# A change to a kernel

A Trainium2 kernel in raw Bass. Each change is traced through the code before it is run; then its result is given, and at the end why.

## The inputs

From the reference program:

~~~python
D_MODEL = 1024
BATCH = 1
SEQ = 256
DEPTH = 2
HG_HEADS = 4
HG_DK = 128
HG_DV = 128
HG_F = HG_HEADS * HG_DK
HG_V = HG_HEADS * HG_DV
HG_CHUNK = 64
SB_HEADS = 8
SB_DH = 64
SB_W = SB_HEADS * SB_DH
SB_BLOCK = 128
PEER_HEADS = 8
PEER_NKEYS = 128
PEER_N = PEER_NKEYS * PEER_NKEYS
PEER_DKEY = 128
PEER_TOPK = 16
PEER_TOK_BLOCK = 16
DN_ALPHA = (2.0 * DEPTH) ** 0.25
DN_BETA = (8.0 * DEPTH) ** -0.25
LN_EPS = 1e-5
RMS_EPS = 1e-6
IN_SIZES = (HG_F, HG_F, HG_V, HG_V, SB_W, SB_W, SB_W, D_MODEL, D_MODEL)
IN_WIDTH = sum(IN_SIZES)
IN_SPLITS = tuple(int(s) for s in np.cumsum(IN_SIZES)[:-1])
GRID_W = 64
CTX_LEN = 256
N_MIXERS = 2
N_HEADS = 16
N_KV_HEADS = 4
HEAD_DIM = D_MODEL // N_HEADS
GROUP = N_HEADS // N_KV_HEADS
Q_DIM = N_HEADS * HEAD_DIM
KV_DIM = N_KV_HEADS * HEAD_DIM
WINDOW = 128
BLOCK = 128
ROPE_THETA = 10000.0
ROPE_QUARTER = HEAD_DIM // 4
CONV_WIDTH = 3
D_FF = 2816
N_MOD = 9
NEG_INF = -1e30
HALF_STEP = 0.5
_drawn_inputs = setup_inputs
def setup_inputs(seed=0):
    out = dict(first_inputs(seed))
    for name, value in second_inputs(seed + 1).items():
        if name != "x":
            out[name + "_2"] = value
    return out
def setup_inputs(seed=0):
    import zlib
    import numpy as np
    out = dict(_drawn_inputs(seed))
    spreads = {}
    factors = {'b_ada': 4.563, 'lb_logits': 8.0, 'hg_norm_g': 32.316, 'attn_sink_2': 8.0}
    for name, (base, spread) in spreads.items():
        noise = np.random.default_rng([zlib.crc32(name.encode()), seed]).standard_normal(out[name].shape)
        drawn = base * np.exp(spread * noise) if base else spread * noise
        out[name] = jnp.asarray(drawn.astype(out[name].dtype))
    for name, factor in factors.items():
        out[name] = (out[name] * factor).astype(out[name].dtype)
    return out
~~~

## The kernel

This version passes the check below. Parts that the changes do not touch are left out, as marked.

~~~python
import math
from contextlib import ExitStack
import numpy as np
import concourse.bass as bass
from concourse import mybir
F32 = mybir.dt.float32
U32 = mybir.dt.uint32
F32R = mybir.dt.float32r
ALU = mybir.AluOpType
ACT = mybir.ActivationFunctionType
AX_X = mybir.AxisListType.X
P = 128
D = 1024
KC = D // P
SEQ = 256
# ... lines 16 to 22 left out
SB_DH = 64
PEER_HEADS = 8
TOPK = 16
# ... lines 26 to 34 left out
QUARTERS = 4
# ... lines 36 to 45 left out
        self.sem = sem
        self.base = 0
    def at(self, k):
        return self.base + k
class Steps:
    def __init__(self, eng, count):
        self.eng, self.count, self.n = eng, count, count.base
    def tick(self, ins):
        ins.then_inc(self.count.sem, 1)
        self.n += 1
        self.count.base = self.n
    def wait(self):
        self.eng.wait_ge(self.count.sem, self.n)
    def link(self, ins):
        self.tick(ins)
        self.wait()
# ... lines 62 to 85 left out
        self.source, self.split, self.first, self.index = source, split, first, index
# ... lines 87 to 90 left out
class WeightStream:
# ... lines 92 to 97 left out
    def add(self, name, n, chunks, cols, source, split=True):
        assert n >= 2
        first = sum(g.n for g in self.groups)
        index = sum(g.n for g in self.groups if g.split == split)
        self.groups.append(Group(name, n, chunks, cols, source, split, first, index))
    def begin(self, name):
        assert self.group().name == name, (name, self.group().name)
    def end(self):
        self.now += 1
    def group(self, after=0):
        at = self.now + after
# ... lines 109 to 121 left out
        at = g.starts(2 * half)
        return self.raw[:, 2 * parity + half, (c0 - at) * g.cols:(c1 - at) * g.cols]
    def load(self, sp, at, t, parity):
        g = self.groups[at]
        for half in range(2):
# ... lines 127 to 129 left out
            elif at > 0:
                before = self.groups[at - 1]
                self.wait_raw_free(sp, before, before.n + t - 2, half)
            dst = self.raw_part(g, parity, half, c0, c1).rearrange("p (c n) -> p c n", n=g.cols)
            sp.dma_start(dst, g.source(t, c0, c1)).then_inc(self.landed[2 * parity + half], 32)
    def feed(self, sp, f=0, n=None):
# ... lines 136 to 159 left out
    def split_hi(self, act, tile, quarters=range(QUARTERS)):
# ... lines 161 to 163 left out
        for k in quarters:
# ... lines 165 to 167 left out
            act.activation(self.hi[:, k, 0:g.chunks[k] * g.cols],
                           self.raw_part(g, parity, k // 2, g.starts(k), g.starts(k + 1)),
                           ACT.Copy).then_inc(self.hi_made.sem, 1)
    def split_lo(self, dve, tile, quarters=range(QUARTERS)):
        if tile is None:
            return
        g, t, parity, _ = tile
# ... lines 175 to 183 left out
        parity, at = g.place(j, turn)
# ... lines 185 to 196 left out
    def section_done(self, mm):
        mm.then_inc(self.used.sem if self.group().split else self.whole_used.sem, 1)
def columns(w, cols):
    if isinstance(cols, range):
        first, step = cols.start // 512, cols.step // 512
# ... lines 202 to 213 left out
def _build(nc, ctx, a, out):
    def sb(name, shape, dt=F32):
        return ctx.enter_context(nc.sbuf_tensor(name, shape, dt))
    def signal(name):
        return Signal(ctx.enter_context(nc.semaphore(name)))
# ... lines 219 to 224 left out
    hT_hi = sb("hT_hi", [P, KC, SEQ], F32R)
    hT_lo = sb("hT_lo", [P, KC, SEQ], F32R)
    hT = (hT_hi, hT_lo)
    ident = sb("ident", [P, P])
    tri = sb("tri", [P, P])
    before = sb("before", [P, P])
# ... lines 231 to 234 left out
    vcol = sb("vcol", [P, 4, P])
# ... lines 236 to 247 left out
    ps = ctx.enter_context(nc.psum_tensor("ps", [P, 4, 1024], F32))
    arena, parts, side = None, None, None
# ... lines 250 to 252 left out
    def begin_parts(name, size, dt=F32R, side_size=0):
# ... lines 254 to 256 left out
        if side_size:
            side = inner.enter_context(nc.sbuf_tensor(f"side_{name}", [P, side_size], F32))
        parts = None
        if size:
            parts = inner.enter_context(nc.sbuf_tensor(f"parts_{name}", [P, size], dt))
    def begin_stretch(name, arena_size, parts_size, side_size=0):
        nonlocal arena
        inner.close()
        outer.close()
        arena = outer.enter_context(nc.sbuf_tensor(f"arena_{name}", [P, arena_size], F32))
        begin_parts(name, parts_size, F32R, side_size)
    def carve(*shapes, of=None):
        whole = arena if of is None else of
        at, out_ = 0, []
# ... lines 271 to 285 left out
    unit_free = [signal(f"unit_free_{u}") for u in range(2)]
    vec_step = signal("vec_step")
# ... lines 288 to 292 left out
    vec_ready = signal("vec_ready")
    act_ready = signal("act_ready")
# ... lines 295 to 297 left out
    row_landed = [signal(f"rows_landed_{s}") for s in range(GR)]
    row_used = signal("row_used")
    turned = signal("turned")
    masked = signal("masked")
    expd = signal("exponentials_made")
    normalised = signal("normalised")
    summed = signal("summed")
# ... lines 305 to 310 stand in the diff
    y_rooted = signal("y_rooted")
    x_added = signal("x_added")
    x_rooted = signal("x_rooted")
    x_normed = signal("x_normed")
    pair_turned = signal("pair_turned")
    pair_modulated = signal("pair_modulated")
    pair_split = signal("pair_split")
# ... lines 318 to 323 left out
    weights = WeightStream(raw, w_hi, w_lo, halves_landed, hi_made, lo_made, used, whole_used)
# ... lines 325 to 332 left out
    def add_block_1(l):
# ... lines 334 to 341 left out
        up = [w("w_up_a", l), w("w_up_b", l)]
# ... lines 343 to 346 left out
    def add_ffn(name, l, k, split=True):
# ... lines 348 to 352 left out
    def add_conv(name, split=True):
# ... lines 354 to 359 left out
        at = MOD_BESIDE * l
# ... lines 361 to 381 left out
    V_BMOD = 0
    V_LB, V_HGG = 0, 8
    V_NG, V_CW = 16, 112
    with nc.Block(no_gpsimd_drain=True) as block:
        @block.sync
        def _(sp):
            def small(dst, src):
                sp.dma_start(dst, src).then_inc(loaded.sem, 16)
# ... lines 390 to 415 left out
        def _(pe):
            pe.wait_ge(loaded.sem, loaded.base)
            for g, n in enumerate(group_rows):
                pe.transpose(ps[:, 0, g * P:g * P + n], vrows[0:n, g, :], ident[0:n, 0:n]) \
                    .then_inc(pe_done.sem, 1)
        @block.scalar
        def _(act):
            act.wait_ge(vec_ready.sem, vec_ready.at(1))
            for k, at in enumerate((V_C, V_C2, V_CCTX)):
                ins = act.activation(cond[:, :, k], vcol[:, 0, at:at + 8], ACT.Silu)
            ins.then_inc(act_ready.sem, 1)
        @block.vector
        def _(dve):
# ... lines 429 to 432 left out
            for g, n in enumerate(group_rows):
                ins = dve.tensor_copy(vcol[:, g, 0:n], ps[:, 0, g * P:g * P + n])
                if g < 3:
                    v.tick(ins)
            ins.then_inc(vec_ready.sem, 1)
# ... lines 438 to 441 left out
            for u in range(2):
                dve.memset(stat[:, u:u + 1], 0.0).then_inc(unit_free[u].sem, 1)
# ... lines 444 to 452 left out
        def _(act):
            s = Steps(act, act_step)
            s.link(act.activation(lbcol[:, 1, 0, :], lbcol[:, 1, 0, :], ACT.Sigmoid, scale=-1.0))
        @block.vector
        def _(dve):
            dve.wait_ge(act_step.sem, act_step.base)
            for l in range(DEPTH):
                dve.tensor_scalar(lbcol[:, l, 1, :], lbcol[:, l, 0, :], -1.0, 1.0,
                                  ALU.mult, ALU.add)
    def unit_wait(eng, j, turn):
        eng.wait_ge(unit_free[j].sem, turn + unit_free[j].at(1))
    def units_used(n):
        for u in range(2):
            unit_free[u].base += (n + 1 - u) // 2
# ... lines 467 to 476 left out
    def project_features(pe, t, bank, x_parts, j=None, turn=None, arrive=None):
# ... lines 478 to 481 left out
        for start, n, parts in weights.sections(pe, t, j, turn):
# ... lines 483 to 491 left out
    def project_tokens(pe, t, place, x_parts, chunk0=0, opens=True, closes=True, arrive=None):
        g = weights.group()
        last = sum(g.chunks) - 1
        for start, n, parts in weights.sections(pe, t, t % 2, t // 2):
# ... lines 496 to 505 left out
    def blocks_of(unit):
        return lambda b: ps[:, unit, b * SEQ:(b + 1) * SEQ]
    def tiles_of(unit, width=512):
        return lambda m: ps[:, unit, m * 512:m * 512 + width]
    def split_ahead(act=None, dve=None, tile=None, quarters=range(QUARTERS)):
        if not weights.group().split:
            return
        if act is not None:
            weights.split_hi(act, weights.next_tile(*tile), quarters)
        if dve is not None:
            weights.split_lo(dve, weights.next_tile(*tile), quarters)
    HI_EARLY, LO_EARLY = 3, 2
    def product_wait(eng, t):
        weights.wait_product(eng, t)
# ... lines 520 to 526 left out
    def ada_modulation(l):
        n = ADA_FIRST
        dst, bias = adacol[:, l, :], vcol[:, 0, V_BADA + 48 * l:V_BADA + 48 * (l + 1)]
# ... lines 530 to 532 left out
        with nc.Block(no_gpsimd_drain=True) as block:
            @block.sync
            def _(sp):
                weights.feed(sp)
            @block.tensor
            def _(pe):
# ... lines 539 to 544 left out
                def tile(t, j, turn):
                    unit_wait(pe, j, turn)
# ... lines 547 to 555 left out
            def _(act):
                def tile(t, j, turn):
                    product_wait(act, t)
                    act.copy(row[:, j, :], ps[:, j, 0:512]).then_inc(mod_rows.sem, 1)
                with_last(n, act, tile)
                weights.split_hi(act, ahead)
            @block.vector
            def _(dve):
                def tile(t, j, turn):
                    if j == 1:
                        for back in (1, 0):
# ... lines 567 to 569 left out
                            dve.tensor_tensor(dst[:, at], ps[:, 1 - back, 512:516], bias[:, at],
                                              ALU.add).then_inc(unit_free[1 - back].sem, 1)
# ... lines 572 to 577 left out
    def modulated_features(src, scale, shift, full, gain=None):
# ... lines 579 to 638 left out
    def context_norm(scale, shift, gain, full, experts, heads):
        normed = y_tok
        with nc.Block(no_gpsimd_drain=True) as block:
# ... lines 642 to 651 left out
            def _(act):
# ... lines 653 to 659 left out
                for t in range(TT):
                    act.activation(normed[:, t, :], z_tok[:, t, :], ACT.Copy,
                                   scale=stat[:, 4 + t:5 + t]).then_inc(act_ready.sem, 1)
# ... lines 663 to 688 left out
    def input_projection(l, qa, sg, km, ia, ga, qb, kb, vb):
# ... lines 690 to 693 left out
        with nc.Block(no_gpsimd_drain=True) as block:
            @block.sync
            def _(sp):
                weights.feed(sp)
# ... lines 698 to 719 left out
            def _(dve):
                for t in range(n):
# ... lines 722 to 730 left out
                    else:
                        dst = flat.get(t, tokens.get(t)).rearrange("p h t -> p (h t)")
# ... lines 733 to 740 left out
            def _(sp):
                weights.feed(sp)
            @block.tensor
            def _(pe):
                for t in range(4):
                    unit_wait(pe, t % 2, t // 2)
                    project_features(pe, t, blocks_of(t % 2), hT)
            @block.scalar
            def _(act):
                for t in range(4):
                    split_ahead(act=act, tile=(t, t % 2, t // 2))
                    product_wait(act, t)
                    g = gates[:, t * 4:(t + 1) * 4, :].rearrange("p b t -> p (b t)")
                    act.activation(g, ps[:, t % 2, :], ACT.Sigmoid).then_inc(unit_free[t % 2].sem, 1)
            @block.vector
            def _(dve):
                for t in range(4):
                    split_ahead(dve=dve, tile=(t, t % 2, t // 2))
# ... lines 759 to 766 left out
            def _(sp):
                beside.feed(sp)
# ... lines 769 to 930 left out
        scale = 1.0 / math.sqrt(SB_DH)
# ... lines 932 to 943 left out
                def _(sp):
                    beside.feed(sp)
# ... lines 946 to 1034 left out
            def _(sp):
                weights.feed(sp)
            @block.tensor
            def _(pe):
                for k, src in enumerate((oaT, obT)):
                    project_features(pe, k, lambda b, k=k: ps[:, 2 * k + b // 4,
                                                              b % 4 * SEQ:(b % 4 + 1) * SEQ], src)
            @block.scalar
            def _(act):
                for t in range(2):
                    split_ahead(act=act, tile=(t, t, 0))
                act.wait_ge(vec_ready.sem, vec_ready.at(1))
                act.activation(hT_hi[:], gates[:, 0:KC, :], ACT.Copy).then_inc(act_ready.sem, 1)
# ... lines 1048 to 1094 left out
            def _(sp):
                load_rows(sp, l, 0)
                weights.feed(sp)
            @block.tensor
            def _(pe):
                broadcast_row(pe, lambda c: adacol[:, l, 16 + c:17 + c], 2).then_inc(pe_done.sem, 1)
                for t in range(2):
                    project_tokens(pe, t, tiles_of(t), hT)
# ... lines 1103 to 1130 left out
            def _(sp):
                for half in range(2):
                    sp.dma_start(keys[:, :, half * 64:(half + 1) * 64],
                                 a["sub_keys"][l, half].rearrange("h n d -> n h d")) \
                      .then_inc(loaded.sem, 16)
                weights.feed(sp)
# ... lines 1137 to 1241 left out
        def feed(self, sp):
            weights.feed(sp, self.first, self.first + self.tiles)
        def end_phase(self):
            self.first += self.tiles
            for signal_ in (mod_rows, mod_turned, mod_copied):
                signal_.base += self.tiles
            if self.first == weights.group().n:
                weights.end()
# ... lines 1250 to 1295 left out
            def _(sp):
                weights.feed(sp)
            @block.tensor
            def _(pe):
                mod_tensor(pe)
            @block.scalar
            def _(act):
                for t in range(TT):
                    mod_scalar(act, t * (pairs // 2), pairs if t else pairs // 2)
                    act.wait_ge(vec_ready.sem, vec_ready.at(t + 1))
                    act.activation(gate[:, t], gate[:, t], ACT.Exp).then_inc(act_ready.sem, 1)
# ... lines 1307 to 1373 left out
    HEADS = 2 * TT * PEER_HEADS
    EXPERT_UNIT = 2
    class Experts:
# ... lines 1377 to 1410 left out
        def use(self, dve, head, first, last, turn=0):
# ... lines 1412 to 1438 left out
        def end_phase(self, heads):
            self.done += heads
        def alone(self, heads):
            with nc.Block(no_gpsimd_drain=True) as block:
                fetching(block, self, heads)
                @block.vector
                def _(dve):
                    head = 0
# ... lines 1447 to 1458 left out
                def _(act):
                    act.activation(self.acts, self.acts, ACT.Gelu).then_inc(act_ready.sem, 1)
                @block.vector
                def _(dve):
                    v = Steps(dve, vec_step)
                    dve.wait_ge(act_ready.sem, act_ready.at(1))
                    v.link(dve.tensor_tensor(self.acts, self.acts,
                                             self.gate.rearrange("p t h k -> p (t h k)"), ALU.mult))
            act_ready.base += 1
        def end(self):
# ... lines 1469 to 1477 left out
            def _(gp):
                experts.fetch(gp, heads)
    def peer_end(l, y):
        ahead = weights.first_tile(weights.group())
        with nc.Block(no_gpsimd_drain=True) as block:
            @block.sync
            def _(sp):
                load_rows(sp, l, 1)
            @block.tensor
            def _(pe):
                broadcast_row(pe, lambda c: adacol[:, l, 40 + c:41 + c], 3).then_inc(pe_done.sem, 1)
            @block.scalar
            def _(act):
                act.wait_ge(pe_done.sem, pe_done.at(1))
                act.copy(rows[:, 0, :], ps[:, 3, :]).then_inc(act_ready.sem, 1)
                act.wait_ge(vec_ready.sem, vec_ready.at(1))
                act.activation(stat[:, 6:8], stat[:, 4:6], ACT.Sqrt).then_inc(act_ready.sem, 1)
                weights.split_hi(act, ahead)
            @block.vector
            def _(dve):
# ... lines 1498 to 1501 left out
                pieces = [(t, k * 512, last[t][:, k * 512:(k + 1) * 512])
# ... lines 1503 to 1513 left out
            def _(sp):
                weights.feed(sp)
            fetching(block, experts, heads)
            @block.tensor
            def _(pe):
                def tile(t, j, turn):
                    unit_wait(pe, j, turn)
                    project_features(pe, t, blocks_of(j), h, j, turn)
                in_pairs(11, pe, tile)
# ... lines 1523 to 1545 left out
    def token_gate_up(block, name, hff, silu, prod, entry):
        weights.begin(f"gu_{name}")
        @block.sync
        def _(sp):
            weights.feed(sp)
        arrive, row_kept = entry(block)
        @block.tensor
        def _(pe):
            def tile(t, j, turn):
                unit_wait(pe, j, turn)
# ... lines 1556 to 1561 left out
        def _(act):
            def tile(t, j, turn):
                split_ahead(act=act, tile=(t, j, turn))
                product_wait(act, t)
                unit_wait(act, j, turn)
# ... lines 1567 to 1570 left out
        def _(dve):
            v = Steps(dve, vec_step)
            start = v.n
            def tile(t, j, turn):
# ... lines 1575 to 1577 left out
                dve.tensor_tensor(prod[:, j, :], silu[:, j, :], ps[:, j, 512:1024],
                                  ALU.mult).then_inc(unit_free[j].sem, 1)
                dve.wait_ge(unit_free[j].sem, turn + unit_free[j].at(2))
                v.n = start + t
                v.link(dve.tensor_copy(hff[0][:, at], prod[:, j, :]))
                dve.tensor_tensor(hff[1][:, at], prod[:, j, :], hff[0][:, at].bitcast(F32),
                                  ALU.subtract).then_inc(hidden_made.sem, 1)
# ... lines 1585 to 1596 left out
    def squares(act, g, width):
        act.wait_ge(unit_free[g % 2].sem, unit_free[g % 2].at(2 + g // 2))
# ... lines 1599 to 1601 left out
    def token_norm(parts_y, scale, shift, gain, full, gate):
        normed = y_tok
        def register(block):
            split_first = weights.first_tile(weights.group()) if parts_y else None
            @block.tensor
            def _(pe):
# ... lines 1608 to 1616 left out
                for pair in range(KC // 2):
                    if pair % 2 == 0:
                        pe.wait_ge(x_normed.sem, x_normed.at(2 + pair // 2))
# ... lines 1620 to 1623 left out
            def _(act):
# ... lines 1625 to 1628 left out
                for t in range(TT):
# ... lines 1630 to 1633 left out
                    act.activation(stat[:, 10 + t:11 + t], stat[:, 8 + t:9 + t], ACT.Sqrt,
                                   bias=eps[:], scale=1.0 / D).then_inc(x_rooted.sem, 1)
                act.wait_ge(cols_ready.sem, cols_ready.at(1))
                for pair in range(KC // 2):
                    act.wait_ge(pair_turned.sem, pair_turned.at(pair + 1))
                    for c in (2 * pair, 2 * pair + 1):
                        ins = act.activation(full[:, c, :],
                                             ps[:, 2 + c // 4, c % 4 * SEQ:(c % 4 + 1) * SEQ],
                                             ACT.Identity, bias=shift(c), scale=scol[:, c:c + 1])
                    ins.then_inc(pair_modulated.sem, 1)
                act.wait_ge(gate_row_made.sem, gate_row_made.at(1))
                act.copy(rows[:, 0, :], ps[:, 1, :]).then_inc(gate_row_kept.sem, 1)
            @block.vector
            def _(dve):
# ... lines 1648 to 1664 left out
                for pair in range(KC // 2):
                    dve.wait_ge(pair_modulated.sem, pair_modulated.at(pair + 1))
                    at = slice(2 * pair, 2 * pair + 2)
                    v.link(dve.tensor_copy(hT_hi[:, at, :], full[:, at, :]))
                    dve.tensor_tensor(hT_lo[:, at, :], full[:, at, :], hT_hi[:, at, :].bitcast(F32),
                                      ALU.subtract).then_inc(pair_split.sem, 1)
                weights.split_lo(dve, split_first, range(LO_EARLY, QUARTERS))
            split_base, kept_base = pair_split.base, gate_row_kept.base
# ... lines 1673 to 1682 left out
            def arrive(pe, pair):
                pe.wait_ge(pair_split.sem, split_base + pair + 1)
            def row_kept(pe):
                pe.wait_ge(gate_row_kept.sem, kept_base + 1)
# ... lines 1687 to 1708 left out
    def keep_gated(dve, u, g, width):
        cols = slice(g * width, (g + 1) * width)
        for t in (1, 0):
            if t == 0:
                dve.wait_ge(y_squared.sem, y_squared.at(TT * g + 1))
            dve.tensor_tensor(y_tok[:, t, cols], ps[:, u, t * 512:t * 512 + width],
                              rows[:, 0, cols], ALU.mult).then_inc(y_gated.sem, 1)
    def keep_squares(act, u, g, width):
# ... lines 1717 to 1724 left out
    def down(name, hff, experts, heads, row):
        weights.begin(f"down_{name}")
        width = 256
        def copy_group(act, t):
            g = t // 2
            product_wait(act, t)
            src = ps[:, g % 2, :].rearrange("p (t n) -> p t n", t=TT)[:, :, 0:width]
            act.copy(y_tok[:, :, g * width:(g + 1) * width], src).then_inc(unit_free[g % 2].sem, 1)
        parts = [h.rearrange("p (c t) -> p c t", t=SEQ) for h in hff]
        with nc.Block(no_gpsimd_drain=True) as block:
            @block.sync
            def _(sp):
                weights.feed(sp)
            fetching(block, experts, heads)
            @block.tensor
            def _(pe):
                gate_row(pe)
                for t in range(8):
                    g, half = t // 2, t % 2
                    if half == 0:
                        unit_wait(pe, g % 2, g // 2)
# ... lines 1746 to 1748 left out
            def _(act):
                for t in range(8):
                    split_ahead(act=act, tile=(t, t % 2, t // 2))
                    if t % 2:
                        copy_group(act, t)
                        squares(act, t // 2, width)
            @block.vector
            def _(dve):
                gate_columns(dve, *row)
                for t in range(8):
                    split_ahead(dve=dve, tile=(t, t % 2, t // 2))
                    if t // 2 < heads:
                        experts.use(dve, t // 2, 8 * (t % 2), 8 * (t % 2) + 8)
# ... lines 1762 to 1766 left out
    def token_down(block, name, hff):
        weights.begin(f"down_{name}")
        width = 256
        parts = [h.rearrange("p (c t) -> p c t", t=SEQ) for h in hff]
# ... lines 1771 to 1773 left out
        def _(sp):
            weights.feed(sp)
# ... lines 1776 to 1787 left out
        def _(act):
            load_root_table(act)
            for t in range(8):
                split_ahead(act=act, tile=(t, t % 2, t // 2),
                            quarters=range(HI_EARLY if t == last else QUARTERS))
                if t % 2:
                    product_wait(act, t)
                    keep_squares(act, 2 + t // 2 % 2, t // 2, width)
        @block.vector
        def _(dve):
            for t in range(8):
                split_ahead(dve=dve, tile=(t, t % 2, t // 2),
                            quarters=range(LO_EARLY if t == last else QUARTERS))
                if t % 2:
                    product_wait(dve, t)
# ... lines 1803 to 1806 left out
    def project_out(name, h, experts, heads, row):
        weights.begin(name)
        def copy_tile(act, t):
            product_wait(act, t)
            act.copy(y_tok[:, :, t * 512:(t + 1) * 512],
                     ps[:, t, :].rearrange("p (t n) -> p t n", t=TT)).then_inc(unit_free[t].sem, 1)
        with nc.Block(no_gpsimd_drain=True) as block:
            @block.sync
            def _(sp):
                weights.feed(sp)
            fetching(block, experts, heads)
            @block.tensor
            def _(pe):
                gate_row(pe)
                for t in range(2):
                    unit_wait(pe, t, 0)
                    project_tokens(pe, t, tiles_of(t), h)
            @block.scalar
            def _(act):
                for t in range(2):
                    split_ahead(act=act, tile=(t, t, 0))
                    copy_tile(act, t)
                    squares(act, t, 512)
            @block.vector
            def _(dve):
                gate_columns(dve, *row)
                for t in range(2):
                    split_ahead(dve=dve, tile=(t, t, 0))
                    experts.use(dve, 0, 8 * t, 8 * t + 8)
        experts.end_phase(heads)
        gate_columns_made.base += 1
# ... lines 1838 to 1844 stand in the diff
            weights.feed(sp)
# ... lines 1846 to 1865 stand in the diff
    def context_add(parts_y, experts, heads):
        with nc.Block(no_gpsimd_drain=True) as block:
            fetching(block, experts, heads)
            @block.scalar
            def _(act):
                act.wait_ge(vec_ready.sem, vec_ready.at(1))
                act.activation(stat[:, 2:4], stat[:, 0:2], ACT.Sqrt, bias=eps[:], scale=1.0 / D) \
                   .then_inc(act_ready.sem, 1)
            @block.vector
            def _(dve):
                v = Steps(dve, vec_step)
# ... lines 1877 to 1880 left out
                for t in range(TT):
# ... lines 1882 to 1884 left out
                    v.tick(dve.tensor_tensor(z_tok[:, t, :], z_tok[:, t, :], y_tok[:, t, :], ALU.add))
                for head in range(heads):
                    experts.use(dve, head, 0, TOPK)
        experts.end_phase(heads)
# ... lines 1889 to 1893 left out
            def _(act):
                root_of_sums(act)
            @block.vector
            def _(dve):
                sum_squares(dve, parts_y)
                add_scaled(dve, Steps(dve, vec_step))
            @block.sync
            def _(sp):
                for t in range(TT):
                    sp.wait_ge(x_added.sem, x_added.at(t + 1))
                    sp.dma_start(out[0, t * P:(t + 1) * P, :], x_tok[:, t, :]) \
                      .then_inc(stored.sem, 16)
                sp.wait_ge(stored.sem, 16 * TT)
        sums_done()
    def mod_cols(l, k, s):
        return modcol[:, l, k * KC:(k + 1) * KC, s]
    def gain_cols(l, k):
        at = V_NG + (l * 6 + k) * KC
        return vcol[:, 3, at:at + KC]
    def context_norm_in(l, k, gain, full, experts, heads):
        context_norm(mod_cols(l, k + 1, 1), lambda c: modcol[:, l, k * KC + c, 1:2],
                     gain_cols(l, gain), full, experts, heads)
    def enter(parts_y, l, k, gain, weight):
        (full,) = carve((KC, SEQ))
        return token_norm(parts_y, mod_cols(l, k + 1, 0), lambda c: modcol[:, l, k * KC + c, 0:1],
                          gain_cols(l, gain), full,
                          (mod_cols(l, k + 2, 0), gain_cols(l, gain + 1), weight))
    def ffn(name, parts_y, l, k, gain):
        begin_stretch(f"ffn_{name}", 2048, 2 * D_FF * TT)
        hff = carve((D_FF * TT,), (D_FF * TT,), of=parts)
        silu, prod = carve((2, 512), (2, 512))
        with nc.Block(no_gpsimd_drain=True) as block:
            token_gate_up(block, name, hff, silu, prod, enter(parts_y, l, k, gain, 0.5))
            token_down(block, name, hff)
        return 4
    def context_ffn(name, l, k, gain, experts, heads):
        h, hff = carve((KC, SEQ), (D_FF * TT,), of=parts)
        silu = rows[:, 0, :].rearrange("p (u n) -> p u n", u=2)
        context_norm_in(l, k, gain, h, experts, heads[0])
# ... lines 1933 to 1967 stand in the diff
                v = Steps(dve, vec_step)
# ... lines 1969 to 2042 stand in the diff
        context_add(2, experts, 1)
    def rotate(dve, v, t, heads, out_, src, cos, sin, tmp):
        s5 = src.rearrange("p h (a two q) -> p h a two q", a=2, two=2)
        o5 = out_.rearrange("p h (a two q) -> p h a two q", a=2, two=2)
        t4 = tmp.rearrange("p (h a q) -> p h a q", a=2, q=16)
        shape = [P, heads, 2, 16]
        c4 = cos[:, t].unsqueeze(1).to_broadcast(shape)
        n4 = sin[:, t].unsqueeze(1).to_broadcast(shape)
        for half, op in ((0, ALU.subtract), (1, ALU.add)):
# ... lines 2052 to 2055 left out
    def context_keys(h, kz, vz, kzT, experts, heads):
        weights.begin("kv_z")
        with nc.Block(no_gpsimd_drain=True) as block:
            @block.sync
            def _(sp):
                weights.feed(sp)
            fetching(block, experts, heads)
            @block.tensor
            def _(pe):
                for t in range(2):
                    project_tokens(pe, t, tiles_of(3 * t, 256), (h,))
# ... lines 2067 to 2073 left out
            def _(act):
                for t in range(2):
                    split_ahead(act=act, tile=(t, t, 0))
            @block.vector
            def _(dve):
# ... lines 2079 to 2081 left out
                product_wait(dve, 1)
# ... lines 2083 to 2094 left out
    def copy_keys(dve, v, dst, head0, src):
# ... lines 2096 to 2102 left out
        v.wait()
    def queries_and_keys(qk, rot, vx, qkT, cos, sin, tmp, entry):
        heads = NQ + 2 * NKV
        weights.begin("qkv")
        with nc.Block(no_gpsimd_drain=True) as block:
            @block.sync
            def _(sp):
                sp.dma_start(cos, a["k_cos"]).then_inc(loaded.sem, 16)
                sp.dma_start(sin, a["k_sin"]).then_inc(loaded.sem, 16)
                weights.feed(sp)
            arrive, row_kept = entry(block)
# ... lines 2114 to 2128 left out
            def _(act):
                for k in range(2):
                    split_ahead(act=act, tile=(k, k, 0))
                    product_wait(act, k)
                    for t in range(TT):
                        ins = act.activation(qk[:, t, 8 * k:8 * k + 8, :],
# ... lines 2135 to 2137 left out
                ins.then_inc(act_ready.sem, 1)
# ... lines 2139 to 2143 left out
            def _(dve):
# ... lines 2145 to 2147 left out
                product_wait(dve, 2)
                src = ps[:, 2, :].rearrange("p (t n) -> p t n", t=TT)
# ... lines 2150 to 2161 left out
    def window_attention(qkT, kzT, vx, vz, s, pT, band, sink):
        with nc.Block(no_gpsimd_drain=True) as block:
            @block.sync
            def _(sp):
                sp.dma_start(band, a["k_band"]).then_inc(loaded.sem, 16)
                sp.dma_start(sink, a["attn_sink_2"].to_broadcast([P, NQ])).then_inc(loaded.sem, 16)
            @block.tensor
            def _(pe):
# ... lines 2170 to 2185 left out
                for h in range(NQ):
# ... lines 2187 to 2198 left out
                    dst = ps[64 * (h % 2):64 * (h % 2) + 64, 3,
# ... lines 2200 to 2263 left out
        for signal_ in (vec_ready, act_ready, masked, normalised, expd):
# ... lines 2265 to 2267 left out
    for l in range(DEPTH):
# ... lines 2269 to 2280 left out
        at = 4 * ADA_FIRST
# ... lines 2282 to 2296 left out
        _, gates = carve((4096,), (2 * KC, SEQ))
# ... lines 2298 to 2322 left out
        experts = Experts(l, hf_tok, flat_index, gate, grow, acts, small)
# ... lines 2324 to 2327 left out
        else:
            context_ffn("z10", 1, 0, 0, experts, (1, 5, 3, 1))
            h, kz = carve((KC, SEQ), (TT, 2 * NKV, HD), of=parts)
# ... lines 2331 to 2335 left out
        experts.end()
# ... lines 2337 to 2339 left out
    left = ffn("x01", left, 0, 6, 4)
    left = ffn("x10", left, 1, 0, 0)
    begin_stretch("attention", 14336, 0)
    entry = enter(left, 1, 3, 2, 1.0)
    _, qk, rot, vx, qkT, cos, sin, tmp = carve((2048,), (TT, 24, HD), (TT, 24, HD), (TT, 256),
                                               (12, SEQ), (TT, 2, 16), (TT, 2, 16), (24 * 32,))
    queries_and_keys(qk, rot, vx, qkT, cos, sin, tmp, entry)
# ... lines 2347 to 2353 stand in the diff
    s, t = i[:, None], i[None, :]
    levels = [s == t] + [(s // (2 * m) == t // (2 * m)) & (s % (2 * m) < m) & (t % (2 * m) >= m)
                         for m in LEVELS]
    tok = np.arange(SEQ)
    grid_w, quarter = 64, HD // 4
    freq = (np.float32(10000.0) ** (-np.arange(quarter, dtype=np.float32) / np.float32(quarter)))
    ang = np.stack([(tok // grid_w).astype(np.float32)[:, None] * freq,
                    (tok % grid_w).astype(np.float32)[:, None] * freq], axis=1)
# ... lines 2362 to 2367 left out
    return {
# ... lines 2369 to 2373 left out
        "k_iota16": np.tile(np.arange(TOPK, dtype=f), (P, 1)),
# ... lines 2375 to 2415 left out
~~~

## The check

Each version is built for the chip and then run in the instruction-level simulator with its race detector on. The run must end, and the outputs must be finite and agree with the reference within bounds. A version can fail by a data race, a semaphore race, a deadlock, NaN or inf, wrong values, a read of memory that it has not written, or a refusal by the build. The simulator fills memory that was never written with NaN and refuses most reads of bytes that still belong to an earlier tile.

## Change 1, to the kernel above

~~~diff
--- before.py
+++ after.py
@@ -305,6 +305,11 @@
     dots_kept = signal("dots_kept")
     tile_in_psum = signal("tile_in_psum")
     hidden_made = signal("hidden_made")
+    conv_gated = signal("conv_gated")
+    conv_tapped = signal("conv_tapped")
+    conv_mixed = signal("conv_mixed")
+    conv_rounded = signal("conv_rounded")
+    conv_split = signal("conv_split")
     y_squared = signal("y_squared")
     y_gated = signal("y_gated")
     y_summed = signal("y_summed")
@@ -1838,7 +1843,7 @@
         pe_done.base += 1
         units_used(2)
         weights.end()
-    def token_out(block, name):
+    def token_out(block, name, h, ready=None):
         weights.begin(name)
         @block.sync
         def _(sp):
@@ -1846,20 +1851,20 @@
         @block.tensor
         def _(pe):
             for t in range(2):
-                project_tokens(pe, t, tiles_of(t), hT)
+                project_tokens(pe, t, tiles_of(2 + t), h, arrive=None if t else ready)
         @block.scalar
         def _(act):
             load_root_table(act)
             for t in range(2):
                 split_ahead(act=act, tile=(t, t, 0), quarters=range(HI_EARLY if t else QUARTERS))
                 product_wait(act, t)
-                keep_squares(act, t, t, 512)
+                keep_squares(act, 2 + t, t, 512)
         @block.vector
         def _(dve):
             for t in range(2):
                 split_ahead(dve=dve, tile=(t, t, 0), quarters=range(LO_EARLY if t else QUARTERS))
                 product_wait(dve, t)
-                keep_gated(dve, t, t, 512)
+                keep_gated(dve, 2 + t, t, 512)
         y_squared.base += 2 * TT
         y_gated.base += 2 * TT
         weights.end()
@@ -1933,35 +1938,29 @@
         gate_up(name, (h,), (hff,), silu, experts, heads[1])
         down(name, (hff,), experts, heads[2], (mod_cols(l, k + 2, 1), gain_cols(l, gain + 1), 0.5))
         context_add(4, experts, heads[3])
-    def conv_projection(name, h, b_gate, u, up, experts=None, heads=0, entry=None):
-        weights.begin(f"conv_{name}")
+    def conv_tap(k, c):
+        if k == 2:
+            return vcol[:, 1, 72 + c:73 + c]
+        at = V_CW + k * KC + c
+        return vcol[:, 3, at:at + 1]
+    def conv_projection(h, b_gate, u, up, experts, heads):
+        weights.begin("conv_z")
         with nc.Block(no_gpsimd_drain=True) as block:
             @block.sync
             def _(sp):
                 weights.feed(sp)
             fetching(block, experts, heads)
-            arrive, row_kept = entry(block) if entry else (None, None)
             @block.tensor
             def _(pe):
                 for t in range(6):
                     unit_wait(pe, t % 2, t // 2)
-                    if entry and t == 1:
-                        row_kept(pe)
-                    project_features(pe, t, blocks_of(t % 2), h, arrive=None if t else arrive)
+                    project_features(pe, t, blocks_of(t % 2), h)
             @block.scalar
             def _(act):
-                for t in range(6):
-                    split_ahead(act=act, tile=(t, t % 2, t // 2))
-                    if t < 2 and experts is not None:
-                        product_wait(act, t)
-                        act.copy(b_gate[:, 4 * t:4 * t + 4, :],
-                                 ps[:, t % 2, :].rearrange("p (b t) -> p b t", t=SEQ)) \
-                           .then_inc(unit_free[t % 2].sem, 1)
-                    if t not in (2, 3):
-                        continue
+                for t in range(4):
                     product_wait(act, t)
-                    act.copy(u[:, 4 * (t - 2):4 * (t - 1), :],
-                             ps[:, t % 2, :].rearrange("p (b t) -> p b t", t=SEQ)) \
+                    dst = b_gate[:, 4 * t:4 * t + 4, :] if t < 2 else u[:, 4 * (t - 2):4 * (t - 1), :]
+                    act.copy(dst, ps[:, t % 2, :].rearrange("p (b t) -> p b t", t=SEQ)) \
                        .then_inc(unit_free[t % 2].sem, 1)
             @block.vector
             def _(dve):
@@ -1969,74 +1968,151 @@
                 v.tick(dve.memset(up[:, :, 0:1], 0.0))
                 v.tick(dve.memset(up[:, :, SEQ + 1:SEQ + 2], 0.0))
                 for t in range(6):
-                    split_ahead(dve=dve, tile=(t, t % 2, t // 2))
                     if t // 2 < heads:
                         experts.use(dve, t // 2, 8 * (t % 2), 8 * (t % 2) + 8)
-                    if t in (2, 3) or t < 2 and experts is not None:
+                    if t < 4:
                         continue
                     product_wait(dve, t)
-                    src = ps[:, t % 2, :].rearrange("p (b t) -> p b t", t=SEQ)
-                    if t < 2:
-                        dve.tensor_copy(b_gate[:, 4 * t:4 * t + 4, :], src).then_inc(unit_free[t % 2].sem, 1)
-                    else:
-                        at = slice(4 * (t - 4), 4 * (t - 3))
-                        dve.tensor_tensor(up[:, at, 1:SEQ + 1], u[:, at, :], src, ALU.mult) \
-                           .then_inc(unit_free[t % 2].sem, 1)
-        if experts is not None:
-            experts.end_phase(heads)
+                    at = slice(4 * (t - 4), 4 * (t - 3))
+                    dve.tensor_tensor(up[:, at, 1:SEQ + 1], u[:, at, :],
+                                      ps[:, t % 2, :].rearrange("p (b t) -> p b t", t=SEQ),
+                                      ALU.mult).then_inc(unit_free[t % 2].sem, 1)
+        experts.end_phase(heads)
         units_used(6)
         weights.end()
-    def conv_taps(b_gate, up, y, h=None, experts=None, heads=0):
+    def conv_taps(b_gate, up, y, h, experts, heads):
         with nc.Block(no_gpsimd_drain=True) as block:
             fetching(block, experts, heads)
             @block.vector
             def _(dve):
                 v = Steps(dve, vec_step)
-                def tap(k, c):
-                    if k == 2:
-                        return vcol[:, 1, 72 + c:73 + c]
-                    at = V_CW + k * KC + c
-                    return vcol[:, 3, at:at + 1]
                 for c in range(KC):
-                    v.tick(dve.tensor_scalar(y[:, c, :], up[:, c, 0:SEQ], tap(0, c), None, ALU.mult))
+                    v.tick(dve.tensor_scalar(y[:, c, :], up[:, c, 0:SEQ], conv_tap(0, c), None,
+                                             ALU.mult))
                 for k in (1, 2):
                     v.wait()
                     for c in range(KC):
                         v.tick(dve.scalar_tensor_tensor(
-                            out=y[:, c, :], in0=up[:, c, k:k + SEQ], scalar=tap(k, c), in1=y[:, c, :],
-                            op0=ALU.mult, op1=ALU.add))
+                            out=y[:, c, :], in0=up[:, c, k:k + SEQ], scalar=conv_tap(k, c),
+                            in1=y[:, c, :], op0=ALU.mult, op1=ALU.add))
                 v.wait()
-                if h is not None:
-                    v.tick(dve.tensor_tensor(h, y, b_gate, ALU.mult))
-                    for head in range(heads):
-                        experts.use(dve, head, 0, TOPK)
-                    return
-                dve.tensor_tensor(y, y, b_gate, ALU.mult).then_inc(vec_ready.sem, 1)
-                dve.wait_ge(act_ready.sem, act_ready.at(1))
-                v.tick(dve.tensor_tensor(hT_lo[:], y, hT_hi[:].bitcast(F32), ALU.subtract))
-            if h is None:
-                @block.scalar
-                def _(act):
-                    act.wait_ge(vec_ready.sem, vec_ready.at(1))
-                    act.activation(hT_hi[:], y, ACT.Copy).then_inc(act_ready.sem, 1)
-        if experts is not None:
-            experts.end_phase(heads)
-        if h is None:
-            vec_ready.base += 1
-            act_ready.base += 1
+                v.tick(dve.tensor_tensor(h, y, b_gate, ALU.mult))
+                for head in range(heads):
+                    experts.use(dve, head, 0, TOPK)
+        experts.end_phase(heads)
+    def token_conv(block, b_gate, u, up, y, yT, entry):
+        weights.begin("conv_x")
+        pieces = (slice(0, 4), slice(4, 6), slice(6, 8))
+        FIRST = 4
+        @block.sync
+        def _(sp):
+            weights.feed(sp)
+        arrive, row_kept = entry(block)
+        @block.tensor
+        def _(pe):
+            for t in range(6):
+                unit_wait(pe, t % 2, t // 2)
+                if t == 1:
+                    row_kept(pe)
+                project_features(pe, t, blocks_of(t % 2), hT, arrive=None if t else arrive)
+        @block.scalar
+        def _(act):
+            def first_tap(n):
+                act.wait_ge(conv_gated.sem, conv_gated.at(n + 1))
+                for c in range(pieces[n].start, pieces[n].stop):
+                    ins = act.activation(y[:, c, :], up[:, c, 0:SEQ], ACT.Copy, scale=conv_tap(0, c))
+                ins.then_inc(conv_tapped.sem, 1)
+            def round_(n):
+                act.wait_ge(conv_mixed.sem, conv_mixed.at(n + 1))
+                act.activation(yT[0][:, pieces[n], :], y[:, pieces[n], :], ACT.Copy) \
+                   .then_inc(conv_rounded.sem, 1)
+            for t in range(5):
+                split_ahead(act=act, tile=(t, t % 2, t // 2))
+                if t in (2, 3):
+                    product_wait(act, t)
+                    act.copy(u[:, 4 * (t - 2):4 * (t - 1), :],
+                             ps[:, t % 2, :].rearrange("p (b t) -> p b t", t=SEQ)) \
+                       .then_inc(unit_free[t % 2].sem, 1)
+            first_tap(0)
+            split_ahead(act=act, tile=(5, 1, 2), quarters=(0, 1))
+            round_(0)
+            split_ahead(act=act, tile=(5, 1, 2), quarters=(2, 3))
+            first_tap(1)
+            first_tap(2)
+            round_(1)
+            round_(2)
+        @block.vector
+        def _(dve):
+            v = Steps(dve, vec_step)
+            def gate_in(n, t):
+                at, first = pieces[n], 4 * (t - 4)
+                src = ps[:, t % 2, (at.start - first) * SEQ:(at.stop - first) * SEQ]
+                return dve.tensor_tensor(up[:, at, 1:SEQ + 1], u[:, at, :],
+                                         src.rearrange("p (b t) -> p b t", t=SEQ), ALU.mult)
+            def mix(n):
+                at = pieces[n]
+                dve.wait_ge(conv_tapped.sem, conv_tapped.at(n + 1))
+                for k in (1, 2):
+                    for c in range(at.start, at.stop):
+                        v.tick(dve.scalar_tensor_tensor(
+                            out=y[:, c, :], in0=up[:, c, k:k + SEQ], scalar=conv_tap(k, c),
+                            in1=y[:, c, :], op0=ALU.mult, op1=ALU.add))
+                    v.wait()
+                dve.tensor_tensor(y[:, at, :], y[:, at, :], b_gate[:, at, :], ALU.mult) \
+                   .then_inc(conv_mixed.sem, 1)
+            def split(n):
+                at = pieces[n]
+                dve.wait_ge(conv_rounded.sem, conv_rounded.at(n + 1))
+                dve.tensor_tensor(yT[1][:, at, :], y[:, at, :], yT[0][:, at, :].bitcast(F32),
+                                  ALU.subtract).then_inc(conv_split.sem, 1 if n else 2)
+            v.tick(dve.memset(up[:, :, 0:1], 0.0))
+            v.tick(dve.memset(up[:, :, SEQ + 1:SEQ + 2], 0.0))
+            for t in range(4):
+                split_ahead(dve=dve, tile=(t, t % 2, t // 2))
+                if t < 2:
+                    product_wait(dve, t)
+                    dve.tensor_copy(b_gate[:, 4 * t:4 * t + 4, :],
+                                    ps[:, t % 2, :].rearrange("p (b t) -> p b t", t=SEQ)) \
+                       .then_inc(unit_free[t % 2].sem, 1)
+            split_ahead(dve=dve, tile=(4, 0, 2), quarters=(0, 1, 2))
+            product_wait(dve, 4)
+            v.wait()
+            gate_in(0, 4).then_inc(conv_gated.sem, 1)
+            split_ahead(dve=dve, tile=(4, 0, 2), quarters=(3,))
+            mix(0)
+            split_ahead(dve=dve, tile=(5, 1, 2), quarters=(0, 1))
+            split(0)
+            split_ahead(dve=dve, tile=(5, 1, 2), quarters=(2,))
+            product_wait(dve, 5)
+            gate_in(1, 5).then_inc(conv_gated.sem, 1)
+            gate_in(2, 5).then_inc(conv_gated.sem, 1)
+            mix(1)
+            split_ahead(dve=dve, tile=(5, 1, 2), quarters=(3,))
+            split(1)
+            mix(2)
+            split(2)
+        split_base = conv_split.base
+        units_used(6)
+        for signal_ in (conv_gated, conv_tapped, conv_mixed, conv_rounded):
+            signal_.base += len(pieces)
+        conv_split.base += FIRST
+        weights.end()
+        def ready(pe, pair):
+            pe.wait_ge(conv_split.sem, split_base + pair + 1)
+        return ready
     def conv(before):
-        begin_stretch("conv_x", 8208, 0)
+        begin_stretch("conv_x", 8208, 2 * KC * SEQ)
         b_gate, u, up, y = carve((KC, SEQ), (KC, SEQ), (KC, SEQ + 2), (KC, SEQ))
-        conv_projection("x", hT, b_gate, u, up, entry=enter(before, 0, 3, 2, 1.0))
-        conv_taps(b_gate, up, y)
+        yT = carve((KC, SEQ), (KC, SEQ), of=parts)
         with nc.Block(no_gpsimd_drain=True) as block:
-            token_out(block, "convout_x")
+            ready = token_conv(block, b_gate, u, up, y, yT, enter(before, 0, 3, 2, 1.0))
+            token_out(block, "convout_x", yT, ready)
         return 2
     def context_conv(experts):
         h, b_gate, up = carve((KC, SEQ), (KC, SEQ), (KC, SEQ + 2), of=parts)
         u = rows[:, 1:3, :].rearrange("p k (c t) -> p (k c) t", t=SEQ)
         context_norm_in(0, 3, 2, h, experts, 1)
-        conv_projection("z", (h,), b_gate, u, up, experts, 3)
+        conv_projection((h,), b_gate, u, up, experts, 3)
         conv_taps(b_gate, up, u, h, experts, 1)
         project_out("convout_z", (h,), experts, 1, (mod_cols(0, 5, 1), gain_cols(0, 3), 1.0))
         experts.weigh()
@@ -2347,7 +2423,7 @@
     _, scores, pT, band, sink = carve((2048,), (3, TT, 512), (4, SEQ), (TT, 512), (NQ,))
     window_attention(qkT, context_kT[:], vx, context_v[:], scores, pT, band, sink)
     with nc.Block(no_gpsimd_drain=True) as block:
-        token_out(block, "attn_o")
+        token_out(block, "attn_o", hT)
     finish(ffn("x11", 2, 1, 6, 4))
 def constants():
     i = np.arange(P)
~~~

### Trace

1. Hunks in order.
   - Five semaphores are added: `conv_gated`, `conv_tapped`, `conv_mixed`, `conv_rounded`, `conv_split`.
   - `token_out` takes `h` and `ready`. Its two products move from PSUM units 0 and 1 to units 2 and 3, and the keepers follow.
   - `conv_projection` becomes context-only: ACT copies tiles 0 to 3, DVE multiplies tiles 4 and 5, and the `split_ahead` calls go. `conv_taps` becomes context-only too, and `conv_tap` is lifted out.
   - `token_conv` is new. It uses units 0 and 1 for six tiles, the arena buffers `b_gate`, `u`, `up`, `y`, and `yT` in `parts`. It touches `unit_free`, the five new semaphores and the weight splits.
   - `conv` asks for `2 * KC * SEQ` of parts and runs everything in one block. `attn_o` passes `hT`.

2. Space and shapes. The conv arena is 8208 fp32, and parts is 4096 elements, so 12304 elements or 49216 bytes. The `ffn` stretch already takes 2048 + 11264 = 13312 elements, plus whatever the omitted lines keep. The new stretch is smaller. `carve` gives two (KC, SEQ) pieces, the same shape as `hT_hi` and `hT_lo`, in `F32R`. The parts size is used exactly.

3. PSUM units. Does `token_out` tile 0 write unit 2 while `token_norm` still reads it? ACT reads `ps[:, 2 + c // 4, ...]` and then increments `pair_modulated`; DVE waits for that and later increments `pair_split`. PE waits on `pair_split` through `arrive` in conv tile 0, so all four pairs are read before PE reaches tile 5, let alone `token_out`. DVE reads units 0 and 1 for gating while PE writes units 2 and 3, which are different banks. The gate row in `ps[:, 1, :]` is kept before tile 1 by `row_kept(pe)`.

4. `u`, `up` and `b_gate`. ACT writes `u[:, 0:4]` at t=2 and `u[:, 4:8]` at t=3. DVE's `gate_in(0, 4)` reads `u[:, 0:4]` after `product_wait(dve, 4)`, and PE issued tile 4 only after `unit_wait(pe, 0, 2)`. With base b that wait needs b+3: value b+1 on entry, one from t=0 on DVE, one from t=2 on ACT. So u's first half is complete. Tile 5 does the same through unit 1 and t=3. The same chain puts both `b_gate` copies before `mix`. The edge columns of `up` come from two ticked memsets, and `v.wait()` stands before `gate_in(0, 4)`, which then releases ACT through `conv_gated`. `full` from `enter` lies over the start of the arena, where `b_gate` is, but its last reader precedes the last `pair_split`, so product 0 orders the overwrite.

5. The tap handshake, piece 0: `gate_in` raises `conv_gated` to 1, ACT writes `y[:, 0:4]` and raises `conv_tapped` to 1, and `mix(0)` runs k=1, waits, k=2, waits, multiplies and raises `conv_mixed`. `round_(0)` writes `yT[0]` and `split(0)` writes `yT[1]`, adding 2 to `conv_split`. ACT's `first_tap` increments only on its last activation, and the queue is strict FIFO; completion of the earlier ones rests on in-order execution through that pipeline. Pieces 1 and 2 add 1 each, total 4, equal to `FIRST`. `ready` asks for pair+1: pairs 0 and 1 are chunks 0 to 3, pair 2 is chunks 4 and 5, pair 3 is chunks 6 and 7. Every pair matches. The four three-piece semaphores each get three increments and `len(pieces)` is 3.

6. Can ACT and DVE block each other inside `token_conv`? ACT finishes all hi quarters of the tile after 4 before `first_tap(0)`, so DVE's lo quarters 0 to 2 and then 3 can proceed. ACT gives hi quarters 0 and 1 of the tile after 5 before `round_(0)`; DVE does `mix(0)`, those two lo quarters, then `split(0)`. ACT's quarters 2 and 3 come before `first_tap(1)`, and DVE's quarter 2 comes before `gate_in(1, 5)`. `first_tap(2)` precedes `round_(1)`, and DVE raises the third `conv_gated` before `mix(1)`. No cycle shows here. The waits inside the split helpers are left out.

7. Does every tile release its unit? `units_used(6)` executes `unit_free[u].base += (n + 1 - u) // 2`: u=0 gives 7 // 2 = 3, u=1 gives 6 // 2 = 3. The printed increments in `token_conv` are these:
   - t=0: DVE `tensor_copy` on `unit_free[0]`; t=1: the same on `unit_free[1]`.
   - t=2: ACT copy on `unit_free[0]`; t=3: on `unit_free[1]`.
   - t=4: `gate_in(0, 4).then_inc(conv_gated.sem, 1)`, nothing on `unit_free[0]`.
   - t=5: `gate_in(1, 5)` and `gate_in(2, 5)` both go to `conv_gated`, nothing on `unit_free[1]`.

   So each unit gets two increments against a base that moves by three. The removed code closed the count: its t=4 and t=5 multiply ended in `.then_inc(unit_free[t % 2].sem, 1)`.

8. Does anything else supply the missing increment? `mix`, `split`, `first_tap` and `round_` increment only the new semaphores and, through `v.tick`, `vec_step`. `keep_gated` increments `y_gated`. The body of `keep_squares` is partly left out; it is called with u = 2 and 3, beyond the two entries of `unit_free`, and `token_out` adjusts only `y_squared` and `y_gated`. No printed line gives the third increment.

9. Consequence. After conv, `unit_free[0]` holds b+3 and its base is b+3. The next stage is `ffn("x01", ...)`, whose `token_gate_up` has PE run `unit_wait(pe, j, turn)` with j=0, turn=0: the wait is for `unit_free[0]` >= at(1) = b+4. The releases in that stage come from DVE after the product of that very tile, behind `product_wait`. PE therefore waits for an increment that its own tile must precede. ACT and DVE wait on PE for the product. Unit 1 has the same deficit.

10. The context path. `conv_projection` still releases tiles 0 to 3 on ACT and 4 and 5 on DVE, three per unit, so `units_used(6)` fits there. Dropping `split_ahead` is harmless if `conv_z` is added unsplit; that line is left out. `act.activation` with a [P, 1] scale is legal by the Trainium skill's ScalarE page, which allows per-partition pointer operands for scale.

11. Weighing. The handshakes inside `token_conv` and the PSUM move hold. The `unit_free` count is short by one on both units on every schedule, and the next feed-forward stage cannot start its first tile. The forecast is a hang in `ffn("x01")`, with no earlier race found on the printed lines; the residual doubt is the unseen body of `keep_squares`.

Verdict before the run: it deadlocks (chance of passing: 4 in 100).

### Result

The version deadlocked.

~~~text
DeadlockException: Deadlock detected!
simulate(): machine quiescent with 7 timeline(s) still parked — deadlock:
  Core 0: DVE waits for ACT, ACT waits for PE, PE waits for DVE.
  The program has branches, so an instruction said to be still to come may never run.
  Core 0: DVE is stuck at I-20158 (TensorTensor, kernel.py:178): quarters_rounded (Sem102) is 248 and must be >= 249. ACT I-20069 (Activation, kernel.py:168) would add 1, but ACT is stuck at it; 147 more instructions would add to it.
  Core 0: ACT is stuck at I-20069 (Activation, kernel.py:168): quarters_used (Sem100) is 248 and must be >= 249. PE I-19527 (Matmult, kernel.py:479) would add 1, but comes 24 instructions after I-19503, where PE is stuck; 175 more instructions would add to it.
  Core 0: PE is stuck at I-19503 (EventSemaphore, just before kernel.py:479): unit_free_0 (Sem104) is 68 and must be >= 69. DVE I-20174 (TensorTensor, kernel.py:1583) would add 1, but comes 8 instructions after I-20158, where DVE is stuck; 5 more instructions would add to it.
  Core 0: PL is stuck at I-21051 (EventSemaphore): barrier_Pool_Activation_PE_DVE_SP_gather (Sem96) is 0 and must be >= 4. SP I-21049 (EventSemaphore, just after kernel.py:134) would add 1, but comes 32 instructions after I-25898, where SP is stuck; 27 more instructions would add to it.
  Core 0: SP is stuck at I-25898 (FusedRegOps, just before kernel.py:134): quarters_split (Sem103) is 248 and must be >= 250. DVE I-20158 (TensorTensor, kernel.py:178) would add 1, but DVE is stuck at it; 147 more instructions would add to it.
~~~

## Trying a fix

Steps 7 to 9 found it: PE is stuck with `unit_free_0` at 68, needing 69. Two releases met a base moved by three in `units_used(6)`. The release DVE would add lies behind PE's own tile. The repair counts the four releases that exist, covering unit 1 too.

~~~diff
--- before.py
+++ after.py
@@ -2093,5 +2093,5 @@
             split(2)
         split_base = conv_split.base
-        units_used(6)
+        units_used(4)
         for signal_ in (conv_gated, conv_tapped, conv_mixed, conv_rounded):
             signal_.base += len(pieces)
~~~

`units_used(4)` moves each base by two, so `at(1)` equals the b+3 already held. Waits inside `token_conv` are unchanged. Tiles 4 and 5 are read before the block ends, `token_out` writes units 2 and 3, and the next use of units 0 and 1 follows the block's barrier. Later stages take consistent bases. The remaining risk is a race or wrong value in the new handshakes that the deadlock hid. Chance of passing: 88 in 100.

The patched version passed the check.

The run confirms that a base advance of two on each unit matches the releases and that no race or wrong value lay behind the deadlock; the patched version was not run on a chip. The patch cures the fault and gives up no overlap or part of the change. The reads of tiles 4 and 5 are uncounted on `unit_free`, so the next stage's `unit_wait` does not cover them; the next use of units 0 and 1 comes after the end of the block. No other printed place needs mending.

## Why change 1 failed

The rule is the code's own: the increments on each `unit_free` semaphore must equal the amount by which `units_used` advances its base. Before the change, the multiply of tiles 4 and 5 in `conv_projection` ended in `.then_inc(unit_free[t % 2].sem, 1)`, so three releases on each unit met an advance of three. A chip's PE would wait on the same unreachable value; not run.

The trace in hindsight. The trace's forecast was right, and by the right cause. Step 7 decided it: an advance of three counted against two increments delivered on each unit.

Step 9 is false in one detail, "ACT and DVE wait on PE for the product": the message parks ACT on `quarters_used` and DVE on `quarters_rounded`, in the weight splits before the product. The cycle still closes through PE.

The results settle two doubts that rested on left-out lines. Step 8's unseen body of `keep_squares` supplied no third increment. Step 6's unseen split waits did not stop the conv itself, and the patched version ran to the end with them. Step 10's unsplit `conv_z` still rests on a left-out line; the patched version keeps that code unchanged and passes.

To carry over. When a change redirects an instruction's completion increment to a new semaphore, recount the increments left on the old one against the fixed amount by which its base advances, here `units_used(6)`, and then evaluate the next stage's first wait.
